# Two-layer block with latent attention, pooling mixer and product-key experts

A Trainium2 kernel in Tile, and a series of changes to it. Each change is traced through the code, then its result is given.

The kernel runs two layers: latent attention with modulation in layer 0, a banded pooling mixer in layer 1, and a routed expert stage fed through `Route` and `peer`. Modulation vectors are dot products of `w_mod` rows with `silu(c)`; each unit loads one block of 128 rows by DMA and lets VectorE accumulate a single column of `mcol`. A main list of units is paced through the attention steps and drained by `while queue`, while a late list runs during the output projection and loads its rows into the four `wo` slots of `mO`. Biases in `bm` are added to the finished columns, and `fold` combines them with the layer-norm gains into `coef`, which `to_hT` applies while transposing. TensorE matmuls accumulate in PSUM, mostly on operands split into high and low parts, and slot reuse and dependencies are ordered by the tile framework.

## The inputs

The reference program's inputs, by name, type and shape:

~~~text
x: float32 [1, 512, 1024]
c: float32 [1, 1024]
ctx: float32 [1, 256, 1024]
c_ctx: float32 [1024]
w_mod: float32 [2, 1024, 6144]
b_mod: float32 [2, 6144]
ln_g: float32 [2, 2, 1024]
ln_b: float32 [2, 2, 1024]
mla_w_in: float32 [1, 1024, 704]
mla_q_norm: float32 [1, 384]
mla_kv_norm: float32 [1, 256]
mla_w_uq: float32 [1, 384, 1536]
mla_w_ukv: float32 [1, 256, 2048]
mla_w_o: float32 [1, 1024, 1024]
pool_w_in: float32 [1, 1024, 1024]
pool_w_grp: float32 [1, 4, 256, 256]
pool_scale: float32 [1, 1024]
pool_w_out: float32 [1, 1024, 1024]
peer_w_q: float32 [2, 1024, 2048]
peer_k1: float32 [2, 8, 128, 128]
peer_k2: float32 [2, 8, 128, 128]
peer_u: float32 [2, 16384, 1024]
peer_v: float32 [2, 16384, 1024]
~~~

## The kernel

This version passes the check below. Parts that the changes do not touch are left out, as marked.

~~~python
import math
from contextlib import ExitStack
import numpy as np
import concourse.bass as bass
import concourse.tile as tile
from concourse import mybir
from concourse._compat import with_exitstack
from concourse.masks import make_identity
F32 = mybir.dt.float32
BF = mybir.dt.bfloat16
F16 = mybir.dt.float16
I32 = mybir.dt.int32
U32 = mybir.dt.uint32
R32 = mybir.dt.float32r
AF = mybir.ActivationFunctionType
OP = mybir.AluOpType
AX = mybir.AxisListType
PS = bass.MemoryType.PSUM
D = 1024
S = 512
C = 256
L = S + C
NT = S // 128
H = 8
DC = D // 128
QR, KR, RD = 384, 256, 64
DK = 192
NEXP = 16384
TK = 16
NSEL = H * TK
ALPHA = 4.0 ** 0.25
NC_ = 80
ND = 3
TD = ND * 128
GT = 16
GS = 32768.0
CUT = (0, 36, 82, 128)
CMAX = 46
NS = 58
WINDOWS = (2, 4, 8, 16)
def bcast(ap, n):
    return bass.AP(tensor=ap.tensor, offset=ap.offset, ap=[[0, 128], [1, n]])
@with_exitstack
def body(ctx: ExitStack, tc, A):
    nc = tc.nc
    ctx.enter_context(tc.manual_schedule())
    const = ctx.enter_context(tc.tile_pool(name="const", bufs=1))
    small = ctx.enter_context(tc.tile_pool(name="small", bufs=4))
    x_mid = [tc.dram_tile([128, NT, D], F32, name=f"x_mid{l}") for l in range(2)]
    x_out = tc.dram_tile([128, NT, D], F32, name="x_out")
    ident = const.tile([128, 128], F32, name="ident")
    make_identity(nc, ident)
    eps = const.tile([128, 3], F32, name="eps")
    nc.vector.memset(eps[:, 0:1], 1e-5)
    nc.vector.memset(eps[:, 1:2], 1e-6)
    rep = const.tile([128, 128, GT], F16, name="rep")
    nc.gpsimd.iota(rep, pattern=[[1, 128], [0, GT]], base=0, channel_multiplier=0,
                   allow_small_or_imprecise_dtypes=True)
    mcol = [const.tile([128, 6, DC], F32, name=f"mcol{l}") for l in range(2)]
    mctx = const.tile([128, 2, DC], F32, name="mctx")
    lncol = const.tile([128, 2, 2, 2, DC], F32, name="lncol")
    nc.gpsimd.dma_start(lncol, A["lncol"])
    coef = const.tile([128, 3, 2, DC], F32, name="coef")
    class Pool:
        def __init__(self, name, side=None, **kw):
            self.cm = tc.tile_pool(name=name, bufs=1, **({"side": side} if side else {}), **kw)
            self.p = self.cm.__enter__()
        def tile(self, *a, **kw):
            return self.p.tile(*a, **kw)
        def close(self):
            self.cm.__exit__(None, None, None)
    def mm(out, lhsT, rhs, first, last):
        nc.tensor.matmul(out, lhsT, rhs, start=first, stop=last)
    def mm3(out, a, b, first, last):
        nc.tensor.matmul(out, a[0], b[0], start=first, stop=False)
        nc.tensor.matmul(out, a[0], b[1], start=False, stop=False)
        nc.tensor.matmul(out, a[1], b[0], start=False, stop=last)
    def split(hi, lo, src):
        nc.scalar.copy(hi, src)
        nc.vector.tensor_tensor(lo, src, hi.bitcast(F32), op=OP.subtract)
    def row_form(psum, dst, col):
        for half in range(2):
            p = psum.tile([128, 512], F32, name="tr")
            for k in range(4):
                c = half * 4 + k
                nc.tensor.transpose(p[:, k * 128:(k + 1) * 128], col[:, c:c + 1].to_broadcast([128, 128]), ident)
            nc.scalar.copy(dst[:, half * 512:(half + 1) * 512], p)
    def load_ln(ln, l, s):
        nc.sync.dma_start(ln[:, 0, :], bcast(A["ln_g"][l, s], D))
        nc.sync.dma_start(ln[:, 1, :], bcast(A["ln_b"][l, s], D))
    def fold(i, l, s, ml, v):
        nc.vector.tensor_tensor(coef[:, i, 0, :], lncol[:, l, s, 0, :], mcol[ml][:, v + 1, :], op=OP.mult)
        nc.vector.tensor_tensor(coef[:, i, 1, :], lncol[:, l, s, 1, :], mcol[ml][:, v + 1, :], op=OP.mult)
        nc.vector.tensor_tensor(coef[:, i, 1, :], coef[:, i, 1, :], mcol[ml][:, v, :], op=OP.add)
    def norm_begin(wk, y, gate):
        r = wk.tile([128, D], F32, name="nr", bufs=3)
        nc.vector.tensor_tensor(r, y, gate, op=OP.mult)
        return r
    def norm_end(wk, x, r):
        nc.vector.scalar_tensor_tensor(r, x, ALPHA, r, op0=OP.mult, op1=OP.add)
        st = small.tile([128, 2, 6], F32, name="st")
        for k in range(2):
            nc.vector.bn_stats(st[:, k, :], r[:, k * 512:(k + 1) * 512])
        mv = small.tile([128, 4], F32, name="mv")
# ... lines 105 to 110 left out
    def affine(wk, xn, ln, dst, engines):
        o = wk.tile([128, D], F32, name="xo", bufs=1)
        engines[0].tensor_tensor(o, xn, ln[:, 0, :], op=OP.mult)
        engines[1].tensor_tensor(o, o, ln[:, 1, :], op=OP.add)
        nc.gpsimd.dma_start(dst, o)
    def to_hT(psum, dst, xn, i):
        for half in range(2):
            p = psum.tile([128, 512], F32, name="tr")
            for k in range(4):
                c = half * 4 + k
                nc.tensor.transpose(p[:, k * 128:(k + 1) * 128], xn[:, c * 128:(c + 1) * 128], ident)
            for k in range(4):
                c = half * 4 + k
                src = p[:, k * 128:(k + 1) * 128]
                if half:
                    nc.vector.tensor_scalar(dst[:, c, :], src, coef[:, i, 0, c:c + 1], coef[:, i, 1, c:c + 1],
                                            op0=OP.mult, op1=OP.add)
                else:
                    nc.scalar.activation(dst[:, c, :], src, AF.Identity, scale=coef[:, i, 0, c:c + 1],
                                         bias=coef[:, i, 1, c:c + 1])
    WQ = 3
    class Route:
        def __init__(self, l, side):
            self.l, self.side = l, side
            self.keep = Pool("keep", side=side)
            self.ids = self.keep.tile([128, 2, NT, H, TK], F32, name="ids")
            self.T = self.keep.tile([128, NT, H, TK], F32, name="T")
            self.pool = Pool("route", side=side)
            self.hT = self.pool.tile([128, DC, S], F32, name="h2T")
            self.kT = self.pool.tile([128, 2 * H, 128], F32, name="kT")
            self.wq = {}
        def fetch(self):
            for hh in range(WQ):
                self.load(hh)
            nc.sync.dma_start(self.kT, A["peer_k"][self.l])
        def begin(self, p):
            self.q = {}
            for n0, n1 in ((0, TD), (TD, S)):
                for hh in range(2):
                    for c in range(DC):
                        mm(p[:, hh * 512 + n0:hh * 512 + n1], self.wq[hh][:, c, :], self.hT[:, c, n0:n1],
                           c == 0, c == DC - 1)
                    if n1 == S:
                        self.q_copy(hh, p[:, hh * 512:(hh + 1) * 512])
                yield
        def q_copy(self, hh, p):
            self.q[hh] = self.pool.tile([128, S], F32, name="qT", bufs=2)
            nc.scalar.copy(self.q[hh], p)
            self.load(hh + WQ)
        def load(self, hh):
            if hh < 2 * H:
                self.wq[hh] = self.pool.tile([128, DC, 128], F32, name="wq", bufs=WQ)
                nc.sync.dma_start(self.wq[hh], A["peer_w_q"][self.l, hh])
    def mla():
        scale = DK ** -0.5
        m1 = Pool("m1")
        ml = Pool("ml", side="right")
        sc_c = ml.tile([128, D], F32, name="sc_c")
        sc_x = m1.tile([128, D], F32, name="sc_x")
        bm = ml.tile([128, 2, 6, DC], F32, name="bm")
        def mod_load(l, v, ch):
            w = m1.tile([128, D], F32, name="wmod", bufs=4)
            nc.sync.dma_start(w, A["w_mod"][l, v, ch])
            return w
        def dot(w, s, dst, keep=False):
            o = w
            if keep:
                o = m1.tile([128, D], F32, name="mscr")
            nc.vector.scalar_tensor_tensor(o, w, 1.0, s, op0=OP.mult, op1=OP.mult, accum_out=dst)
        qg = m1.tile([128, 3], F32, name="qg")
        kg = m1.tile([128, 2], F32, name="kg")
        rope = m1.tile([128, 2, NT, 32], F32, name="rope")
        m2 = Pool("m2")
        cqT = [m2.tile([128, 3, S], R32, name=f"cqT{k}") for k in range(2)]
        ckvT = [m2.tile([128, 2, L], R32, name=f"ckvT{k}") for k in range(2)]
        krH = m2.tile([128, L], R32, name="krH")
        krS = m2.tile([128, L], R32, name="krS")
        qrH = m2.tile([128, H, S], R32, name="qrH")
        qrL = m2.tile([128, 4, S], R32, name="qrL")
        vt = m2.tile([128, L // 128, D], F32, name="vt")
        ps = Pool("psZ", space=PS)
        def bank(side=False):
            return ps.tile([128, 512], F32, name="c" if side else "b", bufs=2 if side else 6)
        wv = Pool("mv")
        vw = vt[:, 4:6, :]
        rw = vt[:, 2:4, :].rearrange("p a b -> p (a b)")[:, :3 * 512].rearrange("p (a b) -> p a b", a=3)
        vwh = [wv.tile([128, 2, D], R32, name=f"vw{k}") for k in range(2)]
        rwh = [wv.tile([128, 3, 512], R32, name=f"rw{k}") for k in range(2)]
        ss = wv.tile([128, 2, L // 128], F32, name="ss")
        mv = wv.tile([128, L // 128, 2], F32, name="zmv")
        zst = [wv.tile([128, 2, 6], F32, name=f"zst{k}") for k in range(2)]
        junk = wv.tile([128, QR], F32, name="junq")
        nc.vector.memset(ss[:, 0, :], 1.0)
        zside = [wv.tile([128, 640], F32, name=f"zn{k}") for k in range(2)]
        kside = [wv.tile([128, 2, RD], F32, name=f"kr{k}") for k in range(2)]
        zp = Pool("z")
        zA = [bank() for _ in range(NT)]
        zB = [bank() for _ in range(NT // 2)]
        zC = [bank(True) for _ in range(2)]
        ld = {}
        def z_load(c):
            if c >= DC:
                return
            w0, w1 = first if c == 0 else (mod_load(0, 0, c), mod_load(0, 1, c))
            h_ = zp.tile([128, L], F32, name="hz", bufs=3)
            nc.sync.dma_start(h_[:, :S], A["xT"][:, c, :])
            wi = zp.tile([128, 704], F32, name="wi", bufs=4)
            nc.sync.dma_start(wi, A["mla_w_in"][c * 128:(c + 1) * 128, :])
            if c == 0:
                nc.sync.dma_start(sc_x, bcast(A["c_ctx"], D))
            nc.sync.dma_start(h_[:, S:], A["ctxT"][:, c, :])
            ld[c] = (w0, w1, h_, wi)
        nc.sync.dma_start(sc_c, bcast(A["c"], D))
        first = [mod_load(0, v, 0) for v in range(2)]
        nc.sync.dma_start(bm, A["b_mod"])
        nc.scalar.activation(sc_c, sc_c, AF.Silu)
        z_load(0)
        nc.sync.dma_start(qg, A["mla_q_norm"])
        nc.sync.dma_start(kg, A["mla_kv_norm"])
        nc.sync.dma_start(rope, A["rope"])
        z_load(1)
        for c in range(DC):
            w0, w1, h_, wi = ld.pop(c)
            for v, w in ((0, w0), (1, w1)):
                dot(w, sc_c, mcol[0][:, v, c:c + 1], keep=True)
            if c:
                for v, w in ((0, w0), (1, w1)):
                    dot(w, sc_x, mctx[:, v, c:c + 1])
            z_load(c + 2)
            if c == 2:
                nc.sync.dma_start(vw, A["w_v"])
                nc.sync.dma_start(rw, A["w_qr"])
            if c in (4, 5):
                split(vwh[0][:, c - 4], vwh[1][:, c - 4], vw[:, c - 4])
            if c == 6:
                split(rwh[0], rwh[1], rw)
            if c == 0:
                for v in (1, 4):
                    nc.vector.tensor_scalar(bm[:, :, v, :], bm[:, :, v, :], 1.0, None, op0=OP.add)
            nc.vector.tensor_tensor(mcol[0][:, 0:2, c], mcol[0][:, 0:2, c], bm[:, 0, 0:2, c], op=OP.add)
            nc.scalar.activation(h_[:, :S], h_[:, :S], AF.Identity, scale=mcol[0][:, 1, c:c + 1],
                                 bias=mcol[0][:, 0, c:c + 1])
            if c == 0:
                nc.scalar.activation(sc_x, sc_x, AF.Silu)
                for v, w in ((0, w0), (1, w1)):
                    dot(w, sc_x, mctx[:, v, c:c + 1])
            nc.vector.tensor_tensor(mctx[:, :, c], mctx[:, :, c], bm[:, 0, 0:2, c], op=OP.add)
            nc.scalar.activation(h_[:, S:], h_[:, S:], AF.Identity, scale=mctx[:, 1, c:c + 1],
                                 bias=mctx[:, 0, c:c + 1])
            f, e = c == 0, c == DC - 1
            def ctx_part():
                for t in range(2):
                    mm(zC[t][:, :320], h_[:, S + t * 128:S + (t + 1) * 128], wi[:, QR:], f, e)
# ... lines 264 to 273 left out
        nc.scalar.activation(eps[:, 2:3], eps[:, 1:2], AF.Sqrt)
        wp = Pool("mw")
        zs, krs = {}, {}
        def rotate(dst, src, t, heads):
# ... lines 278 to 280 left out
            tmp = wp.tile([128, 4, H, 32], F32, name="rtmp", bufs=2)
# ... lines 282 to 286 left out
            nc.vector.tensor_tensor(dst[:, :, :32], t1, t2, op=OP.subtract)
            nc.vector.tensor_tensor(dst[:, :, 32:], t3, t4, op=OP.add)
        parts = {}
        order = (4, 5, 0, 1, 2, 3)
        def turn(dst, col, tiles, src, gain):
# ... lines 292 to 295 left out
            if gain is None:
                w = slice(col, col + n)
                nc.scalar.copy(krH[:, w], p[:, :n])
                nc.scalar.copy(krS[:64, w], p[:64, :n])
                nc.vector.tensor_tensor(krS[64:, w], p[64:, :n], krH[64:, w].bitcast(F32), op=OP.subtract)
            else:
                nc.scalar.activation(dst[0][:, col:col + n], p[:, :n], AF.Copy, scale=gain)
                nc.vector.scalar_tensor_tensor(dst[1][:, col:col + n], p[:, :n], gain,
                                               dst[0][:, col:col + n].bitcast(F32), op0=OP.mult, op1=OP.subtract)
        hraw, hw, qk = {}, {}, {}
        def head_load(h):
            if h < H:
                w = m2.tile([128, 5, 128], F32, name="hw", bufs=2)
                nc.sync.dma_start(w, A["w_head"][h])
                hraw[h] = w
        def head_split(h):
            if h < H:
                hw[h] = [m2.tile([128, 5, 128], R32, name=f"hw{k}") for k in range(2)]
                split(hw[h][0], hw[h][1], hraw.pop(h))
                head_load(h + 2)
        def project(h, part, p):
            w = hw[h]
            if part == 0:
                qk[h] = ([m2.tile([128, S], R32, name=f"qn{k}", bufs=2) for k in range(2)],
                         [m2.tile([128, L], R32, name=f"kn{k}", bufs=2) for k in range(2)])
                for k in range(3):
                    mm3(p, [w[0][:, k], w[1][:, k]], [cqT[0][:, k], cqT[1][:, k]], k == 0, k == 2)
                split(qk[h][0][0], qk[h][0][1], p)
            else:
                c = slice(0, 512) if part == 1 else slice(512, L)
                n = c.stop - c.start
                for k in range(2):
                    mm3(p[:, :n], [w[0][:, 3 + k], w[1][:, 3 + k]], [ckvT[0][:, k, c], ckvT[1][:, k, c]],
                        k == 0, k == 1)
                split(qk[h][1][0][:, c], qk[h][1][1][:, c], p[:, :n])
        head_load(0)
        head_load(1)
        NL = 12
        units = [(0, v, ch) for v in (2, 3, 4, 5) for ch in range(DC)] + \
                [(1, v, ch) for v in range(6) for ch in range(DC)]
        queue = []
        def unit_load():
            if units:
                u = units.pop(0)
                queue.append((u, mod_load(*u)))
        late = [u[1:] for u in units[-NL:]]
        del units[-NL:]
        lateq = []
        def late_load():
            if late:
                v, ch = late.pop(0)
                w = mO.tile([128, D], F32, name="wo", bufs=4)
                nc.sync.dma_start(w, A["w_mod"][1, v, ch])
                lateq.append((v, ch, w))
        def late_unit(n):
            for _ in range(n):
                if lateq:
                    v, ch, w = lateq.pop(0)
                    dot(w, sc_c, mcol[1][:, v, ch:ch + 1])
                    late_load()
        def unit():
            if queue:
                (l, v, ch), w = queue.pop(0)
                dot(w, sc_c, mcol[l][:, v, ch:ch + 1])
                unit_load()
        for _ in range(3):
            unit_load()
        def v_tile(t, n=1, side=False):
            for half in range(2):
                p = bank(side)
                for k in range(2):
                    a = [x[:, k, t * 128:(t + 1) * 128] for x in ckvT]
                    mm3(p, a, [x[:, k, half * 512:(half + 1) * 512] for x in vwh], k == 0, k == 1)
                nc.scalar.copy(vt[:, t, half * 512:(half + 1) * 512], p)
                for _ in range(n):
                    unit()
        for tiles in ((4, 5), (0, 1, 2, 3)):
            for t in tiles:
                if t < NT:
                    b = zB[t // 2][:, t % 2 * 256:t % 2 * 256 + 192]
                    parts[t] = [zA[t][:, QR:512], b[:, :128], b[:, 128:]]
                else:
                    b = zC[t - NT]
                    parts[t] = [b[:, :128], b[:, 128:256], b[:, 256:320]]
# ... lines 380 to 386 left out
            if tiles[0] == 0:
                v_tile(4, 0, True)
            w = slice(tiles[0], tiles[-1] + 1)
            nc.vector.tensor_tensor(ss[:, 1, w], mv[:, w, 0], mv[:, w, 0], op=OP.mult)
            nc.vector.tensor_tensor(ss[:, 1, w], ss[:, 1, w], mv[:, w, 1], op=OP.add)
            nc.scalar.activation(ss[:, 0:2, w], ss[:, 0:2, w], AF.Sqrt, bias=eps[:, 1:2])
            nc.vector.reciprocal(ss[:, 0:2, w], ss[:, 0:2, w])
            for t in tiles:
                z = zs[t] = wp.tile([128, 640], F32, name="zn", bufs=4) if t < NT else zside[t - NT]
# ... lines 396 to 402 left out
            for t in tiles:
                kr = krs[t] = wp.tile([128, 2, RD], F32, name="kr", bufs=4) if t < NT else kside[t - NT]
                if t < NT:
                    rotate(kr[:, 0:1, :], parts[t][2][:, None, :], t, 1)
                else:
                    nc.scalar.copy(kr[:, 0, :], parts[t][2])
                nc.scalar.copy(kr[:, 1, :], kr[:, 0, :])
            col = S if tiles[0] >= NT else 0
            for k in range(2):
                turn([ckvT[0][:, k], ckvT[1][:, k]], col, tiles,
# ... lines 413 to 420 left out
        def q_rope(t):
            p = bank()
            for k in range(3):
                mm3(p, [x[:, k, t * 128:(t + 1) * 128] for x in cqT], [x[:, k, :] for x in rwh], k == 0, k == 2)
            qr = qrs[t] = wp.tile([128, H, 2, RD], F32, name="qr", bufs=2)
            rotate(qr[:, :, 0, :], p.rearrange("p (h e) -> p h e", h=H), t, H)
            nc.scalar.copy(qr[:, :, 1, :], qr[:, :, 0, :])
        def q_turn(t):
            qr = qrs.pop(t)
            ts = slice(t * 128, (t + 1) * 128)
            for part in range(2):
                p = bank()
# ... lines 433 to 437 left out
                nc.scalar.copy(q, p)
                for r, w in ((0, slice(0, 64)), (1, slice(64, 128))):
                    nc.vector.tensor_tensor(qrL[w, 2 * part:2 * part + 2, ts], p[w, r::2, :],
                                            q[w, r::2, :].bitcast(F32), op=OP.subtract)
        def units_(n):
            for _ in range(n):
                unit()
# ... lines 445 to 466 left out
        ps.close()
        mO = Pool("mO", side="right")
        wo = {}
        def wo_load(h):
            if h < H:
                wo[h] = mO.tile([128, D], F32, name="wo", bufs=4)
                nc.sync.dma_start(wo[h], A["mla_w_o"][h * 128:(h + 1) * 128, :])
        O = mO.tile([128, NT, D], F32, name="O")
        at = Pool("att")
        pa = Pool("psT", space=PS)
        steps = [(h, t) for h in range(H) for t in range(NT)]
        Sx, Px, PTx, sums = {}, {}, {}, {}
        def scores(i):
            h, t = steps[i]
            tok = slice(t * 128, (t + 1) * 128)
            q, k = qk[h]
            r0 = 64 * (h % 2)
            p = pa.tile([128, 1024], F32, name="s", bufs=2)
            for n0, n1 in ((0, 512), (512, L)):
                mm3(p[:, n0:n1], [x[:, tok] for x in q], [x[:, n0:n1] for x in k], True, False)
                mm(p[:, n0:n1], qrH[:, h, tok], krS[:, n0:n1], False, False)
                mm(p[:, n0:n1], qrL[r0:r0 + 64, h // 2, tok], krH[r0:r0 + 64, n0:n1], False, True)
            mx = sums[i] = small.tile([128, 4], F32, name="mx", bufs=6)
            nc.vector.reduce_max(mx[:, 0:1], p[:, :L], axis=AX.X)
            nc.vector.tensor_scalar(mx[:, 1:2], mx[:, 0:1], -scale, None, op0=OP.mult)
            Sx[i] = p
        def soft(i):
            p, mx = Sx.pop(i), sums[i]
            P = Px[i] = at.tile([128, L], F32, name="P", bufs=3)
            nc.scalar.activation(P, p[:, :L], AF.Exp, scale=scale, bias=mx[:, 1:2], accum_out=mx[:, 2:3])
        def turn_p(i):
            P = Px.pop(i)
            pt = pa.tile([128, 1024], F32, name="pt")
            for k in range(L // 128):
                nc.tensor.transpose(pt[:, k * 128:(k + 1) * 128], P[:, k * 128:(k + 1) * 128], ident)
            PT = PTx[i] = at.tile([128, L // 128, 128], F32, name="PT", bufs=2)
            nc.scalar.copy(PT.rearrange("p a b -> p (a b)"), pt[:, :L])
        def weigh(i):
            h, t = steps[i]
            PT, mx = PTx.pop(i), sums.pop(i)
            po = pa.tile([128, 512], F32, name="po")[:, :128]
            for k in range(L // 128):
                mm(po, PT[:, k, :], vt[:, k, h * 128:(h + 1) * 128], k == 0, k == L // 128 - 1)
            nc.vector.reciprocal(mx[:, 3:4], mx[:, 2:3])
            nc.scalar.activation(O[:, t, h * 128:(h + 1) * 128], po, AF.Copy, scale=mx[:, 3:4])
        def projection(j):
            h, part = divmod(j + 1, 4)
            if part < 3 and h + 1 < H:
                project(h + 1, part, pa.tile([128, 512], F32, name="qk"))
# ... lines 516 to 520 left out
        for i, (h, t) in enumerate(steps):
# ... lines 522 to 529 left out
                head_split(h + 2)
            if 6 <= i < 10:
                wo_load(i - 6)
            want = 6 + min(74 - NL, (i + 1) * (74 - NL) // 30)
            while done < want:
                unit()
                done += 1
        while queue:
            unit()
        for l in range(2):
            v = slice(2, 6) if l == 0 else slice(0, 4)
            nc.vector.tensor_tensor(mcol[l][:, v, :], mcol[l][:, v, :], bm[:, l, v, :], op=OP.add)
        fold(0, 0, 0, 0, 3)
        fold(1, 0, 1, 1, 0)
        pa.close()
        at.close()
        m2.close()
        m1.close()
        rt = Route(0, "left")
        wk = Pool("mn", side="right")
        pw = Pool("psW", space=PS)
        grow = wk.tile([128, D], F32, name="grow")
        ln = wk.tile([128, 2, D], F32, name="ln")
        load_ln(ln, 0, 0)
        xr = {}
        def x_load(t):
            if t < NT:
                xr[t] = wk.tile([128, D], F32, name="xr", bufs=2)
                nc.sync.dma_start(xr[t], A["x"][t * 128:(t + 1) * 128, :])
        x_load(0)
        x_load(1)
        class PT_:
            def tile(self, shape, dt, name):
                return pw.tile(shape, dt, name="tr", bufs=4)
        tr = PT_()
        OT = {}
        def o_turn(t):
            OT[t] = [wk.tile([128, H, 128], R32, name=f"OT{k}", bufs=2) for k in range(2)]
            for half in range(2):
                p = tr.tile([128, 512], F32, name="tr")
                for k in range(4):
                    c = half * 4 + k
                    nc.tensor.transpose(p[:, k * 128:(k + 1) * 128], O[:, t, c * 128:(c + 1) * 128], ident)
                split(*[x[:, half * 4:half * 4 + 4, :].rearrange("p a b -> p (a b)") for x in OT[t]], p)
        xn = {}
        woh = [[wk.tile([128, D], R32, name=f"wo{k}{h}") for k in range(2)] for h in range(H)]
        def y_tile(t):
            y = pw.tile([128, 1024], F32, name="y", bufs=2)
            for h in range(H):
                if t == 0:
                    split(woh[h][0], woh[h][1], wo.pop(h))
                    wo_load(h + 4)
                for half in range(2):
                    w = slice(half * 512, (half + 1) * 512)
                    mm3(y[:, w], [x[:, h, :] for x in OT[t]], [x[:, w] for x in woh[h]], h == 0, h == H - 1)
            return y
        def y_norm(t, y):
            r = norm_begin(wk, y, grow)
            xn[t] = norm_end(wk, xr[t], r)
            affine(wk, xn[t], ln, x_mid[0][:, t, :], (nc.gpsimd, nc.gpsimd))
        o_turn(0)
        for t in range(NT):
            if t + 1 < NT:
                o_turn(t + 1)
            if t:
                late_unit((0, 4, 1, 2)[t])
            if t == 0:
                row_form(tr, grow, mcol[0][:, 2, :])
            y = y_tile(t)
            if t == 0:
                rt.fetch()
                for _ in range(4):
                    late_load()
            if t:
                to_hT(tr, rt.hT[:, :, (t - 1) * 128:t * 128], xn[t - 1], 0)
                late_unit((0, 3, 0, 2)[t])
            y_norm(t, y)
            x_load(t + 2)
        v = slice(4, 6)
        nc.vector.tensor_tensor(mcol[1][:, v, :], mcol[1][:, v, :], bm[:, 1, v, :], op=OP.add)
        fold(2, 1, 0, 1, 3)
        start = rt.begin(pw.tile([128, 1024], F32, name="y", bufs=2))
        next(start)
        to_hT(tr, rt.hT[:, :, 3 * 128:], xn[3], 0)
        next(start)
        pw.close()
        wk.close()
        mO.close()
        ml.close()
        return rt
    def pool_mixer(fin):
        dG, pu, rows_at = fin.dG, fin.psU, fin.rows_at
# ... lines 622 to 624 left out
        band = fin.flat[:, NT * D:NT * D + 4 * 3 * 144].rearrange("p (g v n) -> p g v n", g=4, v=3)
        nc.sync.dma_start(band, A["band"])
        fin.rest()
        pw = Pool("psP", space=PS)
        class TR:
            def tile(self, shape, dt, name):
                return pw.tile(shape, dt, name="tr", bufs=2)
        tr = TR()
        zp = Pool("pmZ", side="right")
        wh, hq = {}, {}
        def halves(src, name, bufs):
            x = [zp.tile([128, D], R32, name=f"{name}{k}", bufs=bufs) for k in range(2)]
            split(x[0], x[1], src)
            return x
        def z_tile(t, hook):
            if t == 3:
                ps = [pu.tile([128, 512], F32, name=n) for n in ("pA", "pG")]
            else:
                p = pw.tile([128, 1024], F32, name="y", bufs=2)
                ps = [p[:, :512], p[:, 512:]]
            h_ = hf.pop(t)
            hh = hq.pop(t, None)
            for c in range(DC):
                if c == (5 if t == 3 else 3):
                    hook()
                k = c - 1 if t == 3 and c < 5 else c if t != 3 else -1
                if k >= 0 and k not in wh:
                    wh[k] = halves(win[k], f"w{k}", 1)
                for half in range(2):
                    w = slice(half * 512, (half + 1) * 512)
                    if t == 3:
                        mm(ps[half], h_[:, c, :], win[c][:, w], c == 0, c == DC - 1)
                    else:
                        mm3(ps[half], [x[:, c * 128:(c + 1) * 128] for x in hh], [x[:, w] for x in wh[c]],
                            c == 0, c == DC - 1)
# ... lines 660 to 662 left out
        for i, t in enumerate(order):
            if i + 1 < NT:
                xn = fin.tile(order[i + 1])
            def hook():
                if i + 1 < NT:
                    h_ = hf[order[i + 1]] = rows_at(8 + (i + 1) % 2, 1)[:, 0, :].rearrange("p (c n) -> p c n", c=DC)
                    to_hT(tr, h_, xn, 1)
                    hq[order[i + 1]] = halves(h_.rearrange("p a b -> p (a b)"), "hf", 2)
            z_tile(t, hook)
        zp.close()
        fin.close()
        mX = Pool("pmX", side="left")
        yT = [mX.tile([128, DC, S], R32, name=f"yT{k}") for k in range(2)]
        wout = [mX.tile([128, DC, D], R32, name=f"wout{k}") for k in range(2)]
        wg = rows_at(12, 2).rearrange("p a (b n) -> p (a b) n", n=256)
        nc.sync.dma_start(wg, A["pool_w_grp"].rearrange("g (c p) n -> p (g c) n", p=128))
        pT = rows_at(8, 4).rearrange("p a (b n) -> p (a b) n", n=S)
        psc = mX.tile([128, DC], F32, name="psc")
        nc.sync.dma_start(psc, A["pool_scale"])
        raw = win
        for c in range(DC):
            nc.sync.dma_start(raw[c], A["pool_w_out"][c * 128:(c + 1) * 128, :])
        for c in range(DC):
            p = tr.tile([128, 512], F32, name="tr")
            for t in range(NT):
                lo, hi = max(0, t * 128 - 8), min(S, t * 128 + 136)
                nc.tensor.matmul(p[:, lo:hi], z[:, t, c * 128:(c + 1) * 128],
                                 band[:, c // 2, (t > 0) + (t == NT - 1), lo - (t * 128 - 8):hi - (t * 128 - 8)],
                                 start=t == 0, stop=t == NT - 1, skip_group_check=True)
            nc.scalar.copy(pT[:, c, :], p)
        for c in range(DC):
            g, k = divmod(c, 2)
            p = tr.tile([128, 512], F32, name="tr")
# ... lines 696 to 701 left out
        dG.close()
        rt = Route(1, "right")
        rt.fetch()
        wk = Pool("pn", side="left")
        grow = wk.tile([128, D], F32, name="grow")
        ln = wk.tile([128, 2, D], F32, name="ln")
        load_ln(ln, 1, 0)
        xr = {}
        def x_load(t):
            if t < NT:
                xr[t] = wk.tile([128, D], F32, name="xr", bufs=2)
                nc.sync.dma_start(xr[t], x_out[:, t, :])
        x_load(0)
        x_load(1)
        row_form(tr, grow, mcol[1][:, 2, :])
        xn = {}
        for t in range(NT):
            y = pw.tile([128, 1024], F32, name="y", bufs=2)
# ... lines 720 to 730 left out
        start = rt.begin(pw.tile([128, 1024], F32, name="y", bufs=2))
# ... lines 732 to 768 left out
    def peer(rt):
        l, X = rt.l, rt.side
        Y = "right" if X == "left" else "left"
        dG = Pool("gates", side=Y)
        ring = dG.tile([128, NS, TD], F32, name="ring")
# ... lines 774 to 776 left out
        hH = pp.tile([128, DC, TD], R32, name="hH")
        hL = pp.tile([128, DC, TD], R32, name="hL")
        h2g = pp.tile([128, D], F32, name="h2g", tag="ga")
        I1T = pp.tile([128, TD], F16, name="I1T")
        I2T = pp.tile([128, TD], F16, name="I2T")
        gT = pp.tile([128, 2, TD], F16, name="gT")
        idx = pp.tile([128, NSEL], I32, name="idx")
        ga = pp.tile([128, NSEL], F32, name="ga_")
        wa = pp.tile([128, NSEL], F32, name="wa")
# ... lines 786 to 790 left out
        NB = 128
        PRE = NS - CUT[1]
        LEAD = 3
        GEND = 120
# ... lines 795 to 803 left out
        def fetch(n):
            while st["fetch"] < min(n, len(seq)):
                kind, b, k = seq[st["fetch"]]
                r = d1.tile([128, 512], F32, name="raw", bufs=6)
                src = A["peer_uT"] if kind == "U" else A["peer_v"]
                nc.sync.dma_start(r, src[l, b, :, k * 512:(k + 1) * 512])
                raw[st["fetch"]] = r
                st["fetch"] += 1
        def prep(n):
            while st["prep"] < min(n, len(seq)):
                i = st["prep"]
                r = raw.pop(i)
                h_ = d1.tile([128, 512], R32, name="hi", bufs=5)
                l_ = d1.tile([128, 512], R32, name="lo", bufs=5)
                split(h_, l_, r)
                HL[i] = (h_, l_)
                st["prep"] += 1
        gel, WHL, Wt = {}, {}, {}
        A0 = ring[:, NS - PRE:, :]
        def u_block(b, hook=None):
            p = psU.tile([128, 512], F32, name="pG" if b < PRE + 2 and b % 2 else "pA")
# ... lines 825 to 836 left out
            else:
                gel[b] = d2.tile([128, TD], F32, name="gel", bufs=2)
# ... lines 839 to 841 left out
        def part(o, shape):
            n = math.prod(shape)
            p = flat[:, 4096 + o:4096 + o + n]
            if len(shape) == 1:
                return p
            names = "abcd"[:len(shape)]
            return p.rearrange(f"p ({' '.join(names)}) -> p {' '.join(names)}", **dict(zip(names, shape)))
        def score(hh, qT, between=None):
            p = psA.tile([128, 512], F32, name="mm", bufs=4)
# ... lines 851 to 857 left out
            I[hh] = qp.tile([128, NT, TK], U32, name="I", bufs=2)
            top16([(V[hh][:, t, :], I[hh][:, t, :], s_[:, t, :]) for t in range(NT)])
            Ib[hh] = qp.tile([128, NT, TK], BF, name="Ib", bufs=4)
            nc.scalar.copy(Ib[hh], I[hh])
        def pairs(h):
# ... lines 863 to 870 left out
            P = qp.tile([128, NT, TK], U32, name="P", bufs=2)
            top16([(T[:, t, h, :], P[:, t, :], cand[:, t, :]) for t in range(NT)])
            pu = qp.tile([128, NT, TK], U32, name="pu")
# ... lines 874 to 886 left out
            ab = qp.tile([128, 2, NT, TK], BF, name="ab", bufs=2)
# ... lines 888 to 894 left out
            def lookup():
                for half in range(2):
                    eq = look[:, 4 + (2 * h + half) % 4]
                    nc.vector.tensor_tensor(eq, ab[:, half, :, None, :].to_broadcast([128, NT, TK, TK]),
                                            rep[:, None, :TK, :TK].to_broadcast([128, NT, TK, TK]), op=OP.is_equal)
                    nc.vector.tensor_tensor(eq, eq, ix[half], op=OP.mult)
                    for n in (8, 4, 2):
                        pe.tensor_tensor(eq[:, :, :n, :], eq[:, :, :n, :], eq[:, :, n:2 * n, :], op=OP.add)
                    pe.tensor_tensor(ids[:, half, :, h, :], eq[:, :, 0, :], eq[:, :, 1, :], op=OP.add)
            later.append(lookup)
        def h_low(c):
            nc.vector.tensor_tensor(hL[:, c, :], hT[:, c, :TD], hH[:, c, :].bitcast(F32), op=OP.subtract)
        def gather_rows(half):
            p = psA.tile([128, 512], F32, name="mm", bufs=4)
            for c in range(4):
                nc.tensor.transpose(p[:, c * 128:(c + 1) * 128], hT[:, half * 4 + c, TD:], ident)
            nc.scalar.copy(h2g[:, half * 512:(half + 1) * 512], p)
        prev = None
        ub = 0
        for hh in range(2 * H):
            if hh not in rt.q:
                p = psA.tile([128, 512], F32, name="mm", bufs=4)
# ... lines 917 to 940 left out
        def u_next(n=1, hook=None):
            nonlocal ub
            for _ in range(n):
                if ub < PRE + 2:
                    u_block(ub, hook)
                    ub += 1
# ... lines 947 to 955 left out
        sm = qp.tile([128, NT, H], F32, name="sm")
# ... lines 957 to 962 left out
        def route(t):
# ... lines 964 to 966 left out
            if t < ND:
                ts = slice(t * 128, (t + 1) * 128)
                p = psA.tile([128, 512], F32, name="mm", bufs=4)
# ... lines 970 to 989 left out
        acc = [psAcc.tile([128, 2, 512], F32, name=f"acc{t}") for t in range(ND)]
        def w_mul(b):
            Wt[b] = d2.tile([128, TD], F32, name="W", bufs=2)
            nc.vector.tensor_tensor(Wt[b], gel.pop(b), ring[:, b % NS, :], op=OP.mult)
        def w_hi(b):
            wh = d2.tile([128, TD], R32, name="WH", bufs=3)
            nc.scalar.copy(wh, Wt[b])
            WHL[b] = [wh]
        def w_lo(b):
            wl = d2.tile([128, TD], R32, name="WL", bufs=3)
            nc.vector.tensor_tensor(wl, Wt.pop(b), WHL[b][0].bitcast(F32), op=OP.subtract)
            WHL[b].append(wl)
# ... lines 1002 to 1024 left out
        NG = TD // GT
        oh = {}
        def g_oh(c, g):
            ts, n = slice(g * GT, (g + 1) * GT), CUT[c + 1] - CUT[c]
            o1 = d2.tile([128, 128, GT], F16, name="oh1", bufs=2)
            nc.vector.tensor_tensor(o1, I1T[:, None, ts].to_broadcast([128, 128, GT]), rep, op=OP.is_equal)
            eq = d2.tile([128, CMAX, GT], F16, name="eq2", bufs=1)[:, :n]
            nc.vector.tensor_tensor(eq, I2T[:, None, ts].to_broadcast([128, n, GT]), rep[:, CUT[c]:CUT[c + 1], :],
                                    op=OP.is_equal)
            o2 = d2.tile([128, 2, CMAX, GT], F16, name="oh2", bufs=2)[:, :, :n]
# ... lines 1035 to 1037 left out
        def g_mm(c, g, half):
# ... lines 1039 to 1043 left out
            else:
                p = psU.tile([128, 512], F32, name="pG")
# ... lines 1046 to 1055 left out
        def g_pipe(c):
            g_oh(c, 0)
            g_oh(c, 1)
            yield
            for g in range(NG):
                for half in range(2):
                    g_mm(c, g, half)
                    if half and g + 2 < NG:
                        g_oh(c, g + 2)
                    yield
# ... lines 1066 to 1070 left out
        def hook():
            due[0] += per
            while due[0] >= 1.0:
                due[0] -= 1.0
                next(pipe, None)
# ... lines 1076 to 1081 left out
        aa = gpp.tile([128, NSEL], F32, name="aa")
        accg = []
        rows, step = {}, {"i": 0, "f": 0}
        def g_fetch(n):
            while step["f"] < min(n, 2 * NSEL):
                i = step["f"]
                r = gpp.tile([128, D], F32, name="row", bufs=4)
                nc.gpsimd.indirect_dma_start(out=r, out_offset=None,
                                             in_=A["peer_u_rows"] if i < NSEL else A["peer_v_rows"],
                                             in_offset=bass.IndirectOffsetOnAxis(ap=idx[:, i % NSEL:i % NSEL + 1], axis=0))
                rows[i] = r
                step["f"] += 1
        def g_step():
# ... lines 1095 to 1097 left out
            if i < NSEL:
                nc.vector.scalar_tensor_tensor(r, r, 1.0, h2g, op0=OP.mult, op1=OP.mult,
                                               accum_out=aa[:, i:i + 1])
                if i == NSEL - 1:
                    nc.scalar.activation(wa, aa, AF.Gelu)
                    nc.vector.tensor_tensor(wa, wa, ga, op=OP.mult)
                    accg.append(pp.tile([128, D], F32, name="accg", tag="ga"))
# ... lines 1105 to 1110 left out
        def rows_at(i, n):
            return flat[:, 16 * TD + i * D:16 * TD + (i + n) * D].rearrange("p (a b) -> p a b", a=n)
        class Fin:
# ... lines 1114 to 1124 left out
            def tile(self, *a, **kw):
                if len(a) > 1:
                    return psU.tile([128, 512], F32, name="pG")
                return self.norm(*a)
            def load(self, t):
                self.x[t] = rows_at(13 + self.n % 2 if l == 0 else self.n, 1)[:, 0, :]
                self.n += 1
                nc.sync.dma_start(self.x[t], x_mid[l][:, t, :])
# ... lines 1133 to 1142 left out
            def finish(self):
                v = {}
                def begin(t):
                    r = self.r[t] = self.wk.tile([128, D], F32, name="nr", bufs=3)
                    v[t] = small.tile([128, 6], F32, name="fv")
                    nc.vector.tensor_tensor(r, acc[t].rearrange("p a b -> p (a b)"), self.grow, op=OP.mult)
                    nc.vector.scalar_tensor_tensor(r, self.x.pop(t), ALPHA, r, op0=OP.mult, op1=OP.add,
                                                   accum_out=v[t][:, 0:1])
                    nc.vector.tensor_scalar(v[t][:, 1:2], v[t][:, 0:1], -1.0 / D, None, op0=OP.mult)
                    nc.scalar.activation(rows_at(4, 1)[:, 0, :], r, AF.Square, bias=v[t][:, 1:2],
                                         accum_out=v[t][:, 2:3])
                    nc.scalar.activation(v[t][:, 3:4], v[t][:, 2:3], AF.Sqrt, scale=1.0 / D, bias=eps[:, 0:1])
                def end(t):
                    r, o = self.r[t], rows_at(5 + t, 1)[:, 0, :]
                    nc.vector.reciprocal(v[t][:, 4:5], v[t][:, 3:4])
                    nc.vector.scalar_tensor_tensor(v[t][:, 5:6], v[t][:, 1:2], 1.0, v[t][:, 4:5], op0=OP.mult,
                                                   op1=OP.mult)
                    nc.scalar.activation(r, r, AF.Identity, scale=v[t][:, 4:5], bias=v[t][:, 5:6])
                    nc.gpsimd.tensor_tensor(o, r, self.ln[:, 0, :], op=OP.mult)
                    nc.gpsimd.tensor_tensor(o, o, self.ln[:, 1, :], op=OP.add)
                    nc.gpsimd.dma_start(A["out"][t * 128:(t + 1) * 128, :], o)
# ... lines 1164 to 1172 left out
                root = small.tile([128, 1], F32, name="root")
# ... lines 1174 to 1181 left out
            def last(self):
                self.r[3] = norm_begin(self.wk, accg[0], self.grow)
                self.xn = self.norm(3)
            def turn(self):
                if l == 0:
                    self.hf = rows_at(8, 1)[:, 0, :].rearrange("p (c n) -> p c n", c=DC)
                    to_hT(self, self.hf, self.xn, 1)
            def rest(self):
                for t in range(ND):
                    self.r[t] = norm_begin(self.wk, acc[t].rearrange("p a b -> p (a b)"), self.grow)
                psAcc.close()
            def close(self):
                self.wk.close()
# ... lines 1195 to 1215 left out
            def hook(keep=0):
                if left[0] > keep:
                    left[0] -= 1
                    next(pipe, None)
# ... lines 1220 to 1258 left out
def _constants():
    n_freq = RD // 4
    row = np.repeat(np.arange(S // 64), 64).astype(np.float32)
    col = np.tile(np.arange(64), S // 64).astype(np.float32)
# ... lines 1263 to 1278 left out
def kernel(**inputs):
# ... lines 1280 to 1318 left out
    A = {n: nc.dram_tensor(f"in_{n}_dram", a.shape, mybir.dt.from_np(a.dtype), kind="ExternalInput").ap()
         for n, a in arrays.items()}
    A["peer_v"] = A["peer_v_rows"].rearrange("(l b p) d -> l b p d", l=2, b=128)
    A["out"] = nc.dram_tensor("out_0_dram", (S, D), F32, kind="ExternalOutput").ap()
# ... lines 1323 to 1327 left out
~~~

## The check

Each version is built for the chip and then run in the instruction-level simulator with its race detector on. The run must end, and the outputs must be finite and agree with the reference within bounds. A version can fail by a data race (a PSUM bank conflict among them), a semaphore race, a deadlock, NaN or inf, wrong values, a read of memory that it has not written, or a refusal by the build. The simulator fills memory that was never written with NaN and refuses most reads of bytes that still belong to an earlier tile. Tile gives a tile its slot at its first write; tiles of one tag take their slots in the order in which the code first writes them, while other ready work may be reordered; a deadlock over slots is found when the kernel is built.

## Change 1, to the kernel above

~~~diff
--- before.py
+++ after.py
@@ -330,16 +330,14 @@
                 split(qk[h][1][0][:, c], qk[h][1][1][:, c], p[:, :n])
         head_load(0)
         head_load(1)
-        NL = 12
         units = [(0, v, ch) for v in (2, 3, 4, 5) for ch in range(DC)] + \
-                [(1, v, ch) for v in range(6) for ch in range(DC)]
+                [(1, v, ch) for v in range(4) for ch in range(DC)]
         queue = []
         def unit_load():
             if units:
                 u = units.pop(0)
                 queue.append((u, mod_load(*u)))
-        late = [u[1:] for u in units[-NL:]]
-        del units[-NL:]
+        late = [(v, ch) for v in (4, 5) for ch in range(DC)]
         lateq = []
         def late_load():
             if late:
@@ -530,17 +528,18 @@
                 head_split(h + 2)
             if 6 <= i < 10:
                 wo_load(i - 6)
-            want = 6 + min(74 - NL, (i + 1) * (74 - NL) // 30)
+            want = 12 + min(68, (i + 1) * 68 // 30)
             while done < want:
                 unit()
                 done += 1
         while queue:
             unit()
         for l in range(2):
-            v = slice(2, 6) if l == 0 else slice(0, 4)
+            v = slice(2, 6) if l == 0 else slice(0, 6)
             nc.vector.tensor_tensor(mcol[l][:, v, :], mcol[l][:, v, :], bm[:, l, v, :], op=OP.add)
         fold(0, 0, 0, 0, 3)
         fold(1, 0, 1, 1, 0)
+        fold(2, 1, 0, 1, 3)
         pa.close()
         at.close()
         m2.close()
@@ -592,7 +591,7 @@
             if t + 1 < NT:
                 o_turn(t + 1)
             if t:
-                late_unit((0, 4, 1, 2)[t])
+                late_unit(1)
             if t == 0:
                 row_form(tr, grow, mcol[0][:, 2, :])
             y = y_tile(t)
@@ -602,7 +601,7 @@
                     late_load()
             if t:
                 to_hT(tr, rt.hT[:, :, (t - 1) * 128:t * 128], xn[t - 1], 0)
-                late_unit((0, 3, 0, 2)[t])
+                late_unit(5)
             y_norm(t, y)
             x_load(t + 2)
         v = slice(4, 6)
~~~

The change moves four more modulation units into the late list, shifts the unit pacing, adds the layer-1 bias over all six vectors with an early `fold(2, 1, 0, 1, 3)`, and respaces `late_unit`. Two things are to be checked: whether every `mcol[1]` column read by the early bias add and fold is already written, and whether `late_unit` finishes all sixteen late units before the final bias add.

The main list now holds 4 × 8 = 32 units of layer 0 and 4 × 8 = 32 of layer 1 with `v` from 0 to 3. Each `unit()` refills `queue` through `unit_load`, so `while queue:` runs until that list is empty, and `mcol[1][:, 0:4, :]` is complete when the loop over `l` starts. Vectors 4 and 5 are the sixteen entries of `late`. Their writer is the `dot` in `late_unit`, which first runs at `t == 1` of the projection loop, after `pa.close()`.

With `slice(0, 6)` the layer-1 add takes 48 columns as input: 32 written, 16 not. That read breaks the check. `fold(2, 1, 0, 1, 3)` also takes `mcol[1][:, 4, :]` too early, but it stands after the add.

The late count holds: 1 + 5 at each of `t` = 1, 2, 3 asks for 18 units and 16 exist. On a chip these dots overwrite both vectors, and the closing add and fold rebuild `coef[:, 2]`, so only the simulator's rule on unwritten memory is broken.

Verdict: it reads memory that it has not written, or goes out of bounds.

Result: the version read memory that it had not written, or went out of bounds.

~~~text
RuntimeError: Attempt to read data for sbuf tensor mcol1_79 (id: 10) accessed memory that's partially uninitialized
~~~

## Change 2, to the kernel above

~~~diff
--- before.py
+++ after.py
@@ -330,16 +330,14 @@
                 split(qk[h][1][0][:, c], qk[h][1][1][:, c], p[:, :n])
         head_load(0)
         head_load(1)
-        NL = 12
         units = [(0, v, ch) for v in (2, 3, 4, 5) for ch in range(DC)] + \
-                [(1, v, ch) for v in range(6) for ch in range(DC)]
+                [(1, v, ch) for v in range(4) for ch in range(DC)]
         queue = []
         def unit_load():
             if units:
                 u = units.pop(0)
                 queue.append((u, mod_load(*u)))
-        late = [u[1:] for u in units[-NL:]]
-        del units[-NL:]
+        late = [(v, ch) for v in (4, 5) for ch in range(DC)]
         lateq = []
         def late_load():
             if late:
@@ -530,7 +528,7 @@
                 head_split(h + 2)
             if 6 <= i < 10:
                 wo_load(i - 6)
-            want = 6 + min(74 - NL, (i + 1) * (74 - NL) // 30)
+            want = 6 + min(58, (i + 1) * 58 // 30)
             while done < want:
                 unit()
                 done += 1
@@ -592,7 +590,7 @@
             if t + 1 < NT:
                 o_turn(t + 1)
             if t:
-                late_unit((0, 4, 1, 2)[t])
+                late_unit(1)
             if t == 0:
                 row_form(tr, grow, mcol[0][:, 2, :])
             y = y_tile(t)
@@ -602,7 +600,7 @@
                     late_load()
             if t:
                 to_hT(tr, rt.hT[:, :, (t - 1) * 128:t * 128], xn[t - 1], 0)
-                late_unit((0, 3, 0, 2)[t])
+                late_unit(5)
             y_norm(t, y)
             x_load(t + 2)
         v = slice(4, 6)
~~~

The change makes vectors 4 and 5 of layer 1 all late units, sixteen instead of twelve, and respaces the `unit()` and `late_unit` calls. Two things are to be checked: whether `late_unit` writes all of `mcol[1][:, 4:6, :]` before its bias add and `fold(2, 1, 0, 1, 3)`, and whether each late load into a `wo` slot follows the last read of that slot's earlier tile.

`late` holds 2 × 8 = 16 entries. At `t == 0` four `late_load` calls fill `lateq`, and each `late_unit` turn pops one entry, runs its `dot` and loads another while `late` has entries. The running totals are 1 and 6 at `t` = 1, 7 and 12 at `t` = 2, then 13 and 16 at `t` = 3, where the last two turns find `lateq` empty. All sixteen columns of `mcol[1][:, 4:6, :]` are therefore written before the closing add. The main list of 64 is emptied by `while queue:`, so `slice(0, 4)` reads complete vectors, and `fold(2, 1, 0, 1, 3)` gets vectors 3 and 4 with their biases.

The `wo` tag has four slots and 8 + 16 = 24 tiles in order. Late tiles 0 to 3 follow `wo[4]` to `wo[7]`, whose last reads are the `split` calls inside `y_tile(0)`, written before the four loads. Late tile j + 4 is loaded right after the `dot` on late tile j, the earlier owner of its slot. `sc_c` and `bm` sit in `ml`, closed after the last late read.

Verdict: it passes the check.

Result: the version passed the check.

## Change 3, on top of change 2

~~~diff
--- before.py
+++ after.py
@@ -539,6 +539,7 @@
             nc.vector.tensor_tensor(mcol[l][:, v, :], mcol[l][:, v, :], bm[:, l, v, :], op=OP.add)
         fold(0, 0, 0, 0, 3)
         fold(1, 0, 1, 1, 0)
+        fold(2, 1, 0, 1, 3)
         pa.close()
         at.close()
         m2.close()
@@ -590,7 +591,7 @@
             if t + 1 < NT:
                 o_turn(t + 1)
             if t:
-                late_unit(1)
+                late_unit(4)
             if t == 0:
                 row_form(tr, grow, mcol[0][:, 2, :])
             y = y_tile(t)
@@ -600,7 +601,7 @@
                     late_load()
             if t:
                 to_hT(tr, rt.hT[:, :, (t - 1) * 128:t * 128], xn[t - 1], 0)
-                late_unit(5)
+                late_unit(2)
             y_norm(t, y)
             x_load(t + 2)
         v = slice(4, 6)
~~~

The change adds a `fold(2, 1, 0, 1, 3)` right after attention, ahead of the existing later one, and shifts late units from after `to_hT` to before `y_tile`. Two things are to be checked: whether `late_unit` still completes all sixteen late units before the final bias add, and whether `mcol[1][:, 3:5, :]` is written when the added fold reads it.

Four late tiles are loaded at `t == 0`, and every `late_unit` turn loads the next one while `late` has entries. With 4 turns before `y_tile` and 2 after `to_hT`, the totals are 4 and 6, then 10 and 12, then 16 at `t` = 3, where the last two turns find nothing left. All sixteen late units precede the closing bias add, so that place holds.

The added `fold(2, 1, 0, 1, 3)` has `ml` = 1 and `v` = 3. Its first instruction multiplies `lncol` by `mcol[ml][:, v + 1, :]`, which is `mcol[1][:, 4, :]`. Vector 3 comes from the main list, drained by `while queue:`, but all eight columns of vector 4 belong to `late`. Their rows are first loaded after `y_tile(0)`, and their first `dot` runs at `t` = 1, both after the added fold. The fold therefore reads eight columns that hold no written byte.

On a chip the closing fold would recompute `coef[:, 2]`, and the `to_hT` calls between use index 0, so only the simulator's rule is broken.

Verdict: it reads memory that it has not written, or goes out of bounds.

Result: the version read memory that it had not written, or went out of bounds.

~~~text
RuntimeError: Attempt to read data for sbuf tensor mcol1_79 (id: 10) accessed memory that's uninitialized
~~~

## Change 4, on top of change 2

~~~diff
--- before.py
+++ after.py
@@ -164,10 +164,9 @@
     def mla():
         scale = DK ** -0.5
         m1 = Pool("m1")
-        ml = Pool("ml", side="right")
-        sc_c = ml.tile([128, D], F32, name="sc_c")
+        sc_c = m1.tile([128, D], F32, name="sc_c")
         sc_x = m1.tile([128, D], F32, name="sc_x")
-        bm = ml.tile([128, 2, 6, DC], F32, name="bm")
+        bm = m1.tile([128, 2, 6, DC], F32, name="bm")
         def mod_load(l, v, ch):
             w = m1.tile([128, D], F32, name="wmod", bufs=4)
             nc.sync.dma_start(w, A["w_mod"][l, v, ch])
@@ -331,26 +330,12 @@
         head_load(0)
         head_load(1)
         units = [(0, v, ch) for v in (2, 3, 4, 5) for ch in range(DC)] + \
-                [(1, v, ch) for v in range(4) for ch in range(DC)]
+                [(1, v, ch) for v in range(6) for ch in range(DC)]
         queue = []
         def unit_load():
             if units:
                 u = units.pop(0)
                 queue.append((u, mod_load(*u)))
-        late = [(v, ch) for v in (4, 5) for ch in range(DC)]
-        lateq = []
-        def late_load():
-            if late:
-                v, ch = late.pop(0)
-                w = mO.tile([128, D], F32, name="wo", bufs=4)
-                nc.sync.dma_start(w, A["w_mod"][1, v, ch])
-                lateq.append((v, ch, w))
-        def late_unit(n):
-            for _ in range(n):
-                if lateq:
-                    v, ch, w = lateq.pop(0)
-                    dot(w, sc_c, mcol[1][:, v, ch:ch + 1])
-                    late_load()
         def unit():
             if queue:
                 (l, v, ch), w = queue.pop(0)
@@ -539,6 +524,7 @@
             nc.vector.tensor_tensor(mcol[l][:, v, :], mcol[l][:, v, :], bm[:, l, v, :], op=OP.add)
         fold(0, 0, 0, 0, 3)
         fold(1, 0, 1, 1, 0)
+        fold(2, 1, 0, 1, 3)
         pa.close()
         at.close()
         m2.close()
@@ -550,12 +536,11 @@
         ln = wk.tile([128, 2, D], F32, name="ln")
         load_ln(ln, 0, 0)
         xr = {}
-        def x_load(t):
-            if t < NT:
-                xr[t] = wk.tile([128, D], F32, name="xr", bufs=2)
-                nc.sync.dma_start(xr[t], A["x"][t * 128:(t + 1) * 128, :])
-        x_load(0)
-        x_load(1)
+        for t in range(NT):
+            xr[t] = wk.tile([128, D], F32, name="xr", bufs=3)
+            nc.sync.dma_start(xr[t], A["x"][t * 128:(t + 1) * 128, :])
+            if t == 2:
+                break
         class PT_:
             def tile(self, shape, dt, name):
                 return pw.tile(shape, dt, name="tr", bufs=4)
@@ -589,23 +574,17 @@
         for t in range(NT):
             if t + 1 < NT:
                 o_turn(t + 1)
-            if t:
-                late_unit(1)
             if t == 0:
                 row_form(tr, grow, mcol[0][:, 2, :])
             y = y_tile(t)
             if t == 0:
                 rt.fetch()
-                for _ in range(4):
-                    late_load()
+            if t == 1:
+                xr[3] = wk.tile([128, D], F32, name="xr", bufs=3)
+                nc.sync.dma_start(xr[3], A["x"][3 * 128:, :])
             if t:
                 to_hT(tr, rt.hT[:, :, (t - 1) * 128:t * 128], xn[t - 1], 0)
-                late_unit(5)
             y_norm(t, y)
-            x_load(t + 2)
-        v = slice(4, 6)
-        nc.vector.tensor_tensor(mcol[1][:, v, :], mcol[1][:, v, :], bm[:, 1, v, :], op=OP.add)
-        fold(2, 1, 0, 1, 3)
         start = rt.begin(pw.tile([128, 1024], F32, name="y", bufs=2))
         next(start)
         to_hT(tr, rt.hT[:, :, 3 * 128:], xn[3], 0)
@@ -613,7 +592,6 @@
         pw.close()
         wk.close()
         mO.close()
-        ml.close()
         return rt
     def pool_mixer(fin):
         dG, pu, rows_at = fin.dG, fin.psU, fin.rows_at
~~~

The change returns all layer-1 vectors to the main unit list, removes the late machinery and its closing bias add and fold, folds `coef` 2 after attention, and moves `sc_c` and `bm` into `m1`. Two things are to be checked: whether the remaining bias adds cover every vector of `mcol[1]` used later, and whether the `while queue` drain completes all eighty units before `m1.close()`.

The line `v = slice(2, 6) if l == 0 else slice(0, 4)` is untouched, so layer 1 receives its bias on vectors 0 to 3. In the version it starts from, vectors 4 and 5 got theirs from the closing add over `slice(4, 6)`, which stood ahead of `fold(2, 1, 0, 1, 3)`. That add is deleted. Vectors 4 and 5 now hold bare dot products. Row 4 of `bm` also carries the 1.0 added at `c == 0`, so vector 4 lacks both its bias and that one.

The second place holds. The list has 32 + 48 = 80 units, each `unit()` refills `queue` until the list is empty, and `while queue:` stands before `m1.close()`. Every column is written and finite, and `sc_c` and `bm` have their last reads while `m1` is open.

The moved fold multiplies both `lncol` rows of layer 1 at `s` = 0 by the bare vector 4, then adds the biased vector 3. `coef[:, 2]` thus holds a wrong gain and a wrong shift, with no unwritten byte to refuse, and the output departs from the reference.

Verdict: it gives wrong values.

Result: the version gave wrong values.

~~~text
output 0 (1, 512, 1024): relative error 6.211e-02 (under 2e-2 is asked for); farthest at (0, 217, 571): -0.7277258634567261 for 0.017879465594887733
~~~
